# A change to a kernel

A Trainium2 kernel in raw Bass. Each change is traced through the code before it is run; then its result is given, and at the end why.

## The inputs

From the reference program:

~~~python
D_MODEL = 1024
BATCH = 1
SEQ = 128
DEPTH = 2
DEC_BATCH = 1
DEC_SEQ = 512
PAST_LEN = 128
GRID_W = 64
Q_BLOCK = 128
EPS = 1e-6
ROPE_THETA = 10000.0
H_A = 4
DH_A = 32
H_B = 4
DH_B = 64
WIN_R = 8
WIN_C = 16
H_C = 4
Q_LORA = 256
KV_LORA = 128
NOPE_C = 32
ROPE_C = 32
DV_C = 64
CONV_CH = 256
CONV_K = 31
N_BRANCH = 4
N_GROUPS = 4
EXPERTS_PER_GROUP = 4
N_EXPERTS = 16
TOP_K = 2
D_EXPERT = 256
A_QK = H_A * 2 * DH_A
A_V = H_A * 2 * DH_A
B_W = H_B * DH_B
IN_SIZES = (A_QK, A_QK, A_V, B_W, B_W, B_W, Q_LORA, KV_LORA, ROPE_C, 2 * CONV_CH)
IN_COLS = 2 * A_QK + A_V + 3 * B_W + Q_LORA + KV_LORA + ROPE_C + 2 * CONV_CH
kernel_name = 'hybrid_diffusion_prefix_step'
~~~

The reference program's inputs, by name, type and shape:

~~~text
x_prompt: float32 [1, 128, 1024]
x_sample: float32 [1, 512, 1024]
cache_a_k: float32 [1, 2, 128, 4, 64]
cache_a_v: float32 [1, 2, 128, 4, 64]
cache_b_k: float32 [1, 2, 128, 4, 64]
cache_b_v: float32 [1, 2, 128, 4, 64]
cache_c_kv: float32 [1, 2, 128, 128]
cache_c_krope: float32 [1, 2, 128, 32]
c: float32 [1, 1024]
c_ctx: float32 [1024]
norm1_g: float32 [2, 1024]
norm2_g: float32 [2, 1024]
w_ada: float32 [2, 1024, 6144]
b_ada: float32 [2, 6144]
w_in: float32 [2, 1024, 2464]
a_lambda: float32 [2, 4, 32]
a_subln_g: float32 [2, 64]
a_wo: float32 [2, 256, 1024]
b_rpb: float32 [2, 4, 15, 31]
b_wo: float32 [2, 256, 1024]
c_q_norm_g: float32 [2, 256]
c_kv_norm_g: float32 [2, 128]
c_wuq: float32 [2, 256, 256]
c_wukv: float32 [2, 128, 384]
c_wo: float32 [2, 256, 1024]
d_conv_w: float32 [2, 31, 256]
d_conv_b: float32 [2, 256]
d_ln_g: float32 [2, 256]
d_ln_b: float32 [2, 256]
d_wo: float32 [2, 256, 1024]
w_gate: float32 [2, 1024, 4096]
b_gate: float32 [2, 4096]
w_out: float32 [2, 1024, 1024]
moe_w_group: float32 [2, 1024, 4]
moe_b_group: float32 [2, 4]
moe_w_expert: float32 [2, 1024, 16]
moe_b_expert: float32 [2, 16]
moe_w1: float32 [2, 16, 1024, 512]
moe_w2: float32 [2, 16, 256, 1024]
final_norm_g: float32 [1024]
~~~

## The kernel

This version passes the check below. Parts that the changes do not touch are left out, as marked.

~~~python
import math
from contextlib import ExitStack
import concourse.bass as bass
import numpy as np
from concourse import mybir
F32 = mybir.dt.float32
F16 = mybir.dt.float16
BF16 = mybir.dt.bfloat16
I32 = mybir.dt.int32
ALU = mybir.AluOpType
ACT = mybir.ActivationFunctionType
AX_X = mybir.AxisListType.X
ds = bass.ds
P = 128
LAYERS = 2
D = 1024
# ... lines 17 to 31 left out
ADA_UNITS = 6 * D // 512
# ... lines 33 to 51 left out
class Signal:
    def __init__(self, sem, per_layer, before=0):
        self.sem, self.per_layer, self.before = sem, per_layer, before
    def __call__(self, layer, n):
        return self.sem, layer * self.per_layer + (self.before + n)
def build(nc, t):
    ctx = ExitStack()
    with ctx:
        def sb(name, shape, dt=F32):
            return ctx.enter_context(nc.sbuf_tensor(name, shape, dt))
        def sig(name, per_layer=0, before=0):
            return Signal(ctx.enter_context(nc.semaphore(name)), per_layer, before)
# ... lines 64 to 70 left out
        wf = [sb(f"wf{j}", [P, 2048]) for j in range(2)]
        whi = [sb(f"whi{j}", [P, 2048], F16) for j in range(2)]
        wlo = [sb(f"wlo{j}", [P, 2048], F16) for j in range(2)]
        arena = sb("arena", [P, 23072])
        scratch = sb("scratch", [P, 4098])
        bias = sb("bias", [P, HEADS, 14, GRID_W])
        rsb = sb("rsb", [P, TOK])
        zhi = rsb[:, :].bitcast(F16).rearrange("p (c n) -> p c n", c=2)
        zlo = sb("zlo", [P, 2, TOK], F16)
        ident = sb("ident", [P, P])
        ones = sb("ones", [P, P])
        cosb = sb("cosb", [P, TILES - 1, 32])
        sinb = sb("sinb", [P, TILES - 1, 32])
        band = sb("band", [31, 207], BF16)
        prow = arena[0:PC_N, 22400:22528]
        pcol = sb("pcol", [P, PC_N])
        cwrow = arena[0:CONV_K, 22528:22784]
        cw = sb("cw", [P, 2, CONV_K])
        rowg = sb("rowg", [P, 64 + 256 + 128])
        lamc = sb("lamc", [P, 2])
        lamt = sb("lamt", [P, 72])
        wr = sb("wr", [P, KC, 20])
        rbias = sb("rbias", [20, 1])
        gfin = sb("gfin", [P, KC])
        scf = sb("scf", [P, KC, 2])
        csel = sb("csel", [P, 2])
        ada = sb("ada", [P, 6 * KC, 2])
        gs = sb("gs", [P, 2, KC, 2])
        stat = sb("stat", [P, 3, MAPS])
        cfa = sb("cfa", [P, 2, 4])
        cstat = sb("cstat", [P, 3, 10])
        ostat = sb("ostat", [P, 3, 4])
        epsc = sb("epsc", [P, 1])
        wuf = arena[:, 21504:22400]
        lamv = arena[:, 22784:22912].rearrange("p (a n) -> p a n", a=4)
        rprow = arena[0:60, 22976:23007]
# ... lines 107 to 109 left out
        maskb = arena[:, 22912:22976]
        bandf = scratch[0:31, 1700:1907]
        crow = scratch[0:3 * KC, 1910:2038]
        wuhi = sb("wuhi", [P, 2 * 256 + 384], F16)
        wulo = sb("wulo", [P, 2 * 256 + 384], F16)
        PS = ctx.enter_context(nc.psum_tensor("PS", [P, 4, 1024], F32))
        g_rows = nc.dram_tensor("g_rows", [KC, P, 4, TOK], F32, kind="Internal").ap()
        mod_rows = nc.dram_tensor("mod_rows", [1, 4136], F32, kind="Internal").ap()
        proj = arena[:, 0:TILES * TOKCOLS].rearrange("p (t n) -> p t n", t=TILES)
        AR = TILES * TOKCOLS * 2
        ab = arena[:, :].bitcast(F16)
# ... lines 121 to 130 left out
        otok = arena[:, 5120:6656].rearrange("p (s n) -> p s n", s=2)
        wohi = ab[:, AR:AR + 8192].rearrange("p (b c n) -> p b c n", b=4, c=2)
        wolo = ab[:, AR + 18432:AR + 26624].rearrange("p (b c n) -> p b c n", b=4, c=2)
        wox = [arena[:, 6656:8704], bias[:, :, :, :].rearrange("p h r c -> p (h r c)")[:, 0:2048]]
        mhi, mlo = hhi, hlo
        mwa = [arena[:, 2048 * n:2048 * (n + 1)] for n in range(4)]
        mpt = [arena[:, 8192 + 1024 * n:8192 + 1024 * (n + 1)].bitcast(F16) for n in range(8)]
        mwf = mwa[0:3] + [wf[0][:, :], wf[1][:, :], mwa[3]]
        mwhi = mpt[0:3] + [whi[0][:, :], whi[1][:, :], mpt[3]]
        mwlo = mpt[4:7] + [wlo[0][:, :], wlo[1][:, :], mpt[7]]
        htok = arena[:, 16384:16384 + TILES * D].rearrange("p (t n) -> p t n", t=TILES)
# ... lines 142 to 144 left out
               for n in range(4)]
        hshi, hslo = hsv[0:2], hsv[2:4]
# ... lines 147 to 157 stand in the diff
        ytok = arena[:, 0:TILES * D].rearrange("p (t n) -> p t n", t=TILES)
        xsq = scratch[:, 0:1280].rearrange("p (s n) -> p s n", s=2)
        sqt = arena[:, 13312:15360].rearrange("p (s k n) -> p s k n", s=2, k=KC)
        diag = arena[:, 15360:16000].rearrange("p (t n) -> p t n", t=TILES)
        sqy = arena[:, 5120:7168].rearrange("p (s n) -> p s n", s=2)
        gfrow = arena[:, 7168:8192]
        xraw = htok
        gsrow = biasf[:, 0:2048].rearrange("p (s n) -> p s n", s=2)
        shrow = arena[:, 21504:22528]
        shrow0 = [arena[:, 22528:23072], biasf[:, 3072:3552]]
# ... lines 168 to 193 left out
        sgs = ([vhi[:, 0, :].bitcast(F32)[:, 0:320], vlo[:, 0, :].bitcast(F32)[:, 0:320]]
               + [arena[:, o:o + 320] for o in (0, 768, 8704, 9024)])
        def sg(n):
            return sgs[n % 2 + (0 if n < 8 else 2 if n < PREP_HALVES else 4)]
        gback = [v.rearrange("p (b n) -> p b n", b=2)
                 for v in (bias[:, :, :, :].rearrange("p h r c -> p (h r c)")[:, 2048:3328], arena[:, 3840:5120],
                           arena[:, 5120:6400], arena[:, 7424:8704])]
# ... lines 201 to 224 left out
        tie = sb("tie", [P, 4])
        small = wulo[:, :].bitcast(F32)
        rk = small[:, 0:266]
        iota, before = rk[:, 0:P], rk[:, P:2 * P]
# ... lines 229 to 234 left out
        loopf = sb("loopf", [P, 3])
        loopi = sb("loopi", [P, 3], I32)
        zero1 = sb("zero1", [P, 1], I32)
# ... lines 238 to 241 left out
        def bank(n, w=512):
            return PS[:, n // 2, 512 * (n % 2):512 * (n % 2) + w]
# ... lines 244 to 249 left out
        gfin_in = Signal(gain_in.sem, 16, LAYERS * 16)
# ... lines 251 to 254 left out
        x_in = [sig(f"x_in{n}", 16) for n in range(2)]
        x_hi, x_lo = sig("x_hi", 2), sig("x_lo", 2)
# ... lines 257 to 265 stand in the diff
        x_moved = sig("x_moved")
        par_t = sig("par_t", 1)
# ... lines 268 to 287 left out
        proj_ready = sig("proj_ready", 40)
# ... lines 289 to 331 left out
        g_done = sig("g_done", HALVES)
# ... lines 333 to 372 left out
        def passes(pe, out, st_hi, st_lo, mv_hi, mv_lo, first, last):
            for n, (st, mv) in enumerate(((st_hi, mv_hi), (st_hi, mv_lo), (st_lo, mv_hi))):
                ins = pe.matmul(out, st, mv, start=first and n == 0, stop=last and n == 2)
            return ins
        def passes640(pe, pair, st_hi, st_lo, mv_hi, mv_lo, first, last):
            for n, (st, mv) in enumerate(((st_hi, mv_hi), (st_hi, mv_lo), (st_lo, mv_hi))):
                for a, b in SEG:
                    ins = pe.matmul(pr(pair)[:, a:b], st, mv[:, a:b], start=first and n == 0, stop=last and n == 2)
            return ins
        def ran_before(eng):
            b, ran = (eng.value_load(loopi[0:1, n:n + 1], min_val=0, max_val=LAYERS * (PAIRS + 1)) for n in (0, 2))
# ... lines 384 to 401 left out
            done = GATE_SETS[g].stop
# ... lines 403 to 413 stand in the diff
            return [i // KC for i in GATE_SETS.get(g, ()) if i % KC == KC - 1]
        def keytile(tile):
            return tile if tile else 5
        def params_load(eng, l):
            for dst, src in (
# ... lines 419 to 436 left out
            ):
                eng.dma_start(dst, src).then_inc(params_in.sem, 16)
        @block.sync
        def _(sp):
            for dst, src in ((ident[:, :], t["k_ident"]),
# ... lines 442 to 445 left out
                sp.dma_start(dst, src).then_inc(consts_in.sem, 16)
            for tile in range(TILES):
                src = t["x_prompt"][0] if tile == 0 else t["x_sample"][0, P * (tile - 1):P * tile, :]
                sp.dma_start(xtok[:, tile, :], src).then_inc(xs_in[tile // 2].sem, 16)
            def ada_load(layer, n):
                buf, done, _ = ada_slot(layer, n)
                if ada_free(layer, n):
                    sp.wait_ge(*ada_free(layer, n))
                u, q = divmod(n, 2)
                sp.dma_start(buf.rearrange("p (k n) -> p k n", k=4),
                             t["w_ada"][layer:layer + 1, 512 * q:512 * (q + 1), 512 * u:512 * (u + 1)]
                             .rearrange("o (k p) n -> p (o k) n", p=P)).then_inc(done.sem, 16)
            def wr_load(l):
                for dst, src in (
# ... lines 460 to 463 left out
                ):
                    sp.dma_start(dst, src).then_inc(wr_in.sem, 16)
# ... lines 466 to 472 left out
            for n in range(PRE):
                ada_load(0, n)
            for u in range(2):
                in_load(0, u)
            def late_load(l):
                sp.wait_ge(*rn_done(l, 1))
                for n in range(PRE, PRE + 5):
                    ada_load(l, n)
                wr_load(l)
            late_load(0)
            for l in range(LAYERS):
# ... lines 484 to 487 left out
                for u in range(2, IN_UNITS):
                    in_load(l, u)
                    if u == 2:
                        for dst, src in ((tie[:, :], "k_tie"), (cosb[:, :, :], "k_cos"), (sinb[:, :, :], "k_sin")):
                            sp.dma_start(dst, t[src]).then_inc(cache_in.sem, 16)
# ... lines 493 to 505 stand in the diff
                    src = t[name][:, ds(l, 1)]
                    src = src.rearrange("b o s h d -> (b o s) (h d)" if c < 4 else "b o s d -> (b o s) d")
                    off = 256 * c if c < 4 else (1024 if c == 4 else 1152)
                    sp.dma_start(cache[:, off:off + w], src).then_inc(cache_in.sem, 16)
# ... lines 510 to 520 left out
                gate_load(2)
# ... lines 522 to 524 left out
                ahead = l + 1 < LAYERS
                def gates_load(h):
                    sp.dma_start(gback[h % 4], g_rows[h // 2, :, h % 2 * 2:h % 2 * 2 + 2, :]).then_inc(g_back[h % 4].sem, 16)
                for n in range(HALVES):
# ... lines 529 to 532 left out
                    if n % 4 == 2 and 4 <= u + 3 < GATE_UNITS:
                        gate_load(u + 3)
                    if n == 3:
                        gate_load(3)
# ... lines 537 to 589 left out
                def load(e, j, q):
                    if q < 2:
                        src = t["moe_w1"][ds(l, 1), e, 512 * q:512 * (q + 1), :]
                        dst = mwf[3 * j + q].rearrange("p (k n) -> p k n", k=4)
                    else:
                        src = t["moe_w2"][ds(l, 1), e, :, :]
                        dst = mwf[3 * j + q].rearrange("p (k n) -> p k n", k=2)
                    sp.dma_start(dst, src.rearrange("o e (k p) n -> p (o e k) n", p=P)).then_inc(m_in[3 * j + q].sem, 16)
# ... lines 598 to 610 left out
                if ahead:
# ... lines 612 to 642 left out
                if ahead:
                    sp.wait_ge(mw_lo.sem, past * 2 + (p * 4 + 8))
# ... lines 645 to 654 stand in the diff
                                 ).then_inc(gfin_in.sem, 16)
                for c in range(3):
# ... lines 657 to 666 stand in the diff
                sp.wait_ge(*x_copied(0, 4 + tile + 1))
                dst = t["y_prompt"][0] if tile == 0 else t["y_sample"][0, P * (tile - 1):P * tile, :]
                sp.dma_start(dst, ytok[:, tile, :]).then_inc(own_out.sem, 16)
            sp.wait_ge(*own_out(LAYERS, TILES * 16))
        @block.tensor
        def _(pe):
# ... lines 673 to 708 left out
                                    start=True, stop=True)
                ins.then_inc(rn_done.sem, 1)
# ... lines 711 to 733 stand in the diff
                pe.wait_ge(*params_in(l, 17 * 16))
                pe.transpose(bank(5)[:, 0:PC_N], prow[:, :], ident[0:PC_N, 0:PC_N])
# ... lines 736 to 739 left out
            def bands(l, g):
                pe.wait_ge(*rp_ready(l, 1))
                if g >= 3 and (l or g < 6):
                    pe.wait_ge(*bias_ready(l, g - 2))
                for kl in range(8):
                    kc = 8 * g + kl
                    for part in range(3):
                        ins = pe.matmul(bank(band_bank(l, g))[:, kl * 60:(kl + 1) * 60], band[:, 79 - kc:207 - kc],
                                        rp[:, part, :], start=part == 0, stop=part == 2)
                ins.then_inc(band_done.sem, 1)
            ada_unit(0, 0)
            for tile in range(2):
                sum_tile(0, tile)
            ada_unit(0, 1)
# ... lines 754 to 756 left out
            ada_unit(0, 2)
            for g in range(3):
                bands(0, g)
            spread(0, 0)
            ada_unit(0, 3)
            for g in range(3, 6):
                bands(0, g)
            ada_turn(0, 3)
            pe.wait_ge(*ada_done(0, 1))
            for g in range(6, 8):
                bands(0, g)
            for l in range(LAYERS):
# ... lines 769 to 788 left out
                for u in range(2, IN_UNITS):
                    n = 256 if u < IN_UNITS - 1 else 160
                    pe.wait_ge(*w_lo(l, V_IN + u + 1))
                    for tile in range(TILES):
                        g = (u - 2) * TILES + tile
                        if g == LN_MEAN:
                            pe.wait_ge(*proj_ready(l, g - 2))
# ... lines 796 to 801 left out
                        if g == LN_VAR:
                            pe.wait_ge(*proj_ready(l, g - 2))
# ... lines 804 to 810 left out
                        elif g in (LN_MEAN + 2, LN_MEAN + 3):
                            pe.wait_ge(*zc_ready(l, 1))
                        elif g in (LN_VAR + 2, LN_VAR + 3):
                            pe.wait_ge(*zvar_ready(l, 1))
                        else:
                            pe.wait_ge(*proj_ready(l, g - 5))
                        for k in range(KC):
                            ins = passes(pe, bank(g % 6, n), hhi[:, k, tile * P:(tile + 1) * P],
                                         hlo[:, k, tile * P:(tile + 1) * P], whi[u % 2][:, k * n:(k + 1) * n],
# ... lines 820 to 828 stand in the diff
                    if k == 0:
# ... lines 830 to 836 left out
                        ins.then_inc(g_done.sem, 1)
# ... lines 838 to 845 stand in the diff
                    if n <= TILES:
                        if not own:
# ... lines 848 to 851 left out
                        for c in range(0 if own else 2, 3):
# ... lines 853 to 858 stand in the diff
                        if n >= 2:
                            pe.wait_ge(*ab_ready(l, 2 * n - 3))
                        for c in range(4):
                            ins = pe.transpose(bank(4 + 2 * (n % 2))[:, c * P:(c + 1) * P], src[:, c * P:(c + 1) * P],
                                               ident[:, :])
                        ins.then_inc(ab_t.sem, 1)
                    if own:
                        if n:
                            pe.wait_ge(*ab_ready(l, 2 * n))
                        for c in range(4):
# ... lines 869 to 876 stand in the diff
                        for c in range(0 if n <= TILES else 2, 4):
# ... lines 878 to 889 left out
                    gate(2 * n + 1)
# ... lines 891 to 893 left out
                def scores(ti, tile, hd, ms):
# ... lines 895 to 897 left out
                    part = []
                    for m in ms:
                        lo, n, c = (32 * (m % 4), 32, m // 4) if m < 8 else (64 * (m % 2), 64, (m - 8) // 2 + 2)
                        part.append((slice(lo, lo + n), c))
                    for a, b in SEG if tile else SEG[:1]:
                        for n in range(3):
                            for m, (rows, c) in zip(ms, part):
# ... lines 905 to 909 left out
                def turn(ti, tile, hd):
                    if hd < 4:
                        pe.wait_ge(*mix_ready(l, ti * 4 + hd + 1))
                        src = wmix[:, hd % 2, :]
                    else:
                        pe.wait_ge(*ex_ready(l, ti * MAPS + hd + 5))
                        src = ex[:, hd % 4, :]
# ... lines 917 to 919 left out
                    for c in range(TILES if tile else 1):
                        ins = pe.transpose(pr(2)[:, c * P:(c + 1) * P], src[:, c * P:(c + 1) * P], ident[:, :])
# ... lines 922 to 985 left out
                ahead = l + 1 < LAYERS
# ... lines 987 to 1088 left out
                if ahead:
                    params_turn(l + 1)
                down(p * 2 + 4, 0)
                if ahead:
# ... lines 1093 to 1103 stand in the diff
                        pe.wait_ge(*x2_ready(l, tile - 1))
                    elif ahead:
# ... lines 1106 to 1116 left out
                                           ident[:, :])
                    ins.then_inc(yf_done.sem, 1)
# ... lines 1119 to 1128 stand in the diff
                        else:
                            turn_final(step - 1)
        @block.scalar
        def _(act):
            params_load(act, 0)
            for tile in (0, 2, 4):
                act.wait_ge(*xt_done(0, tile + 1))
                ins = act.copy(xT[:, :, tile * P:(tile + 1) * P], PS[:, tile % 4, :].rearrange("p (k n) -> p k n", k=KC))
# ... lines 1137 to 1142 left out
            def square_tile(l, tile):
# ... lines 1144 to 1147 left out
                elif tile >= 2:
# ... lines 1149 to 1161 left out
            def modulate_one(l):
                for k in range(KC):
                    act.wait_ge(*tmp_ready(l, k + 1))
                    for s, (a, b) in enumerate(SEG):
# ... lines 1166 to 1177 stand in the diff
            def lam_exps(l):
                act.wait_ge(*lam_sum(l, 1))
# ... lines 1180 to 1182 left out
            ada_copy(0, 0)
            for tile in range(3, TILES):
                square_tile(0, tile)
            ada_copy(0, 1)
            stds(0, 0)
            ada_copy(0, 2)
# ... lines 1189 to 1195 stand in the diff
                    act.wait_ge(w_in[j].sem, l * (V_ALL // 2 * 16) + (v // 2 + 1) * 16)
                    return act.copy(whi[j][:, a:b] if dst is None else dst, wf[j][:, a:b])
                ahead = l + 1 < LAYERS
# ... lines 1199 to 1203 left out
                act.copy(wuhi[:, :], wuf[:, :]).then_inc(wu_hi.sem, 1)
# ... lines 1205 to 1210 left out
                for u in range(2, IN_UNITS):
                    n = 256 if u < IN_UNITS - 1 else 160
                    for tile in range(TILES):
# ... lines 1214 to 1221 left out
                        if g == LN_VAR + 4:
                            for c in range(2):
# ... lines 1224 to 1231 stand in the diff
                            q = 5 * (u - IN_UNITS + 2) + tile
# ... lines 1233 to 1246 stand in the diff
                        act.copy(vhi[:, 1:5, w], proj[:, 1:5, col:col + 256])
                        act.copy(vhi[:, 5, w], proj[:, 0, col:col + 256]).then_inc(v_hi.sem, 1)
                    else:
                        act.wait_ge(*cache_in(l, 9 * 16))
                        act.copy(vhi[:, 0, 0:512], cache[:, 512:1024]).then_inc(v_hi.sem, 1)
# ... lines 1252 to 1255 left out
                def gate_turn(n):
# ... lines 1257 to 1261 left out
                    act.activation(sg(n), bank(7, 320), ACT.Tanh, scale=0.5,
                                   bias=pcol[:, PC_BG + u % 4 * 8 + d:PC_BG + u % 4 * 8 + d + 1]).then_inc(g_ready.sem, 1)
# ... lines 1264 to 1269 left out
                def turned(n, br, src, ready):
                    tk = slice(n * P, (n + 1) * P)
                    act.mul(qThi[:, 2 * br:2 * br + 2, tk], src[:, 0:256].rearrange("p (c n) -> p c n", c=2), SCALE[br])
                    act.copy(kThi[:, 2 * br:2 * br + 2, cols(n)], src[:, 256:512].rearrange("p (c n) -> p c n", c=2)
                             ).then_inc(ready.sem, 1)
                for n in range(TILES + 2):
# ... lines 1276 to 1281 left out
                    if n <= TILES:
# ... lines 1283 to 1286 left out
                        act.copy(cThi[:, lo:384], bank(0)[:, lo:384]).then_inc(cT_hi.sem, 1)
# ... lines 1288 to 1291 left out
                    elif n == TILES:
                        act.wait_ge(*ab_t(l, 11))
                        act.copy(kThi[:, 0:4, cols(n)], bank(6).rearrange("p (c n) -> p c n", c=4)
# ... lines 1295 to 1299 left out
                    if n:
# ... lines 1301 to 1303 left out
                        else:
                            act.copy(kThi[:, 4:6, cols(n - 1)], bank(3)[:, 256:512].rearrange("p (c n) -> p c n", c=2)
                                     ).then_inc(c_hi.sem, 1)
                    if n <= TILES:
# ... lines 1308 to 1310 left out
                        if own:
                            act.copy(qkc[:, 0:256], bank(1, 256))
                        krope = proj[:, n, C_CKR:C_CKR + 32] if own else cache[:, 1152:1184]
                        qk = qkc[:, 256:512].rearrange("p (h n) -> p h n", h=4)
                        act.copy(qk[:, :, 0:32], kv[:, :, 0:32])
                        act.copy(qk[:, :, 32:64], krope.rearrange("p (o n) -> p o n", o=1).to_broadcast([P, 4, 32]))
                        act.copy(vhi[:, kt, 512:768].rearrange("p (h n) -> p h n", h=4), kv[:, :, 32:96]
# ... lines 1318 to 1349 left out
                def weights_turned(g):
# ... lines 1351 to 1355 left out
                    act.copy(pthi[:, hd % 2, 0:nk], pr(2)[:, 0:nk]).then_inc(pt_hi.sem, 1)
                for g in range(0, HEADS_ALL + 4):
# ... lines 1358 to 1386 left out
                    if HEADS_ALL <= g < HEADS_ALL + 2:
                        b = g - HEADS_ALL
                        act.wait_ge(*x_in[b](l, 16))
                        act.copy(wohi[:, 2 + b, :, :].rearrange("p k n -> p (k n)"), wox[b]).then_inc(x_hi.sem, 1)
# ... lines 1391 to 1404 left out
                def part_high(c, j, ci, q, first=False):
# ... lines 1406 to 1408 left out
                    act.copy(mwhi[3 * j + q], mwf[3 * j + q]).then_inc(mw_hi.sem, 1)
# ... lines 1410 to 1425 left out
                def rows_high(c, j, first=False):
# ... lines 1427 to 1429 left out
                    act.copy(hshi[j], PS[:, 0, :].rearrange("p (k n) -> p k n", k=KC)).then_inc(hs_hi.sem, 1)
# ... lines 1431 to 1441 left out
                def rows_back(c, j, ci):
                    act.wait_ge(my_done.sem, past + (c + 2))
                    act.wait_ge(y_out[j].sem, (ran if j else b) * 16 + (ci * 16 + 16))
                    act.copy(ybuf[j], PS[:, 3, :]).then_inc(my_ready.sem, 1)
# ... lines 1446 to 1473 left out
                if ahead:
                    lam_exps(l + 1)
                rows_back(p * 2 + 4, 0, p + 2)
# ... lines 1477 to 1492 stand in the diff
                        tile = step - 2
# ... lines 1494 to 1496 left out
                        act.wait_ge(*sq_ready(LAYERS, tile + 1))
# ... lines 1498 to 1500 left out
        def _(pool):
            for l in range(LAYERS):
                def low(count, j, dst=None, n=2048, piece=1024):
                    pool.wait_ge(w_hi.sem, count)
                    hi = (whi[j] if dst is None else dst[0])[:, 0:n]
                    lo = (wlo[j] if dst is None else dst[1])[:, 0:n]
# ... lines 1507 to 1514 left out
                for n in range(1, TILES):
                    if n >= 3:
                        low(l * V_ALL + (V_GATE + n - 1), (n - 2) % 2)
                    if n == 1:
                        pool.wait_ge(*proj_ready(l, 40))
# ... lines 1520 to 1587 left out
        def _(dve):
# ... lines 1589 to 1614 left out
            dve.tensor_copy(scp[0][:, :, 0:2], scf[:, :, :]).then_inc(cond_wide.sem, 1)
# ... lines 1616 to 1623 left out
            def norm(l):
# ... lines 1625 to 1636 left out
                for k in range(KC):
                    dve.wait_ge(*hf_ready(l, k + 1))
                    for s, (a, b) in enumerate(SEG):
                        ins = dve.scalar_tensor_tensor(out=hlo[:, k, a:b], in0=tmp4[:, k % 4, a:b], scalar=ada[:, k, s:s + 1],
# ... lines 1641 to 1644 left out
            def bc(ap, shape):
                return ap.to_broadcast(shape)
# ... lines 1647 to 1657 left out
            def params(l):
                dve.wait_ge(*par_t(l, 1))
                dve.tensor_copy(rpf[:, :], bank(5)[0:31, 168:228])
                dve.tensor_copy(pcol[:, 0:PC_BG], bank(5)[:, 0:PC_BG])
                dve.drain()
                dve.tensor_copy(rp[:, 0, :], rpf[:, :])
                dve.tensor_scalar(pcol[:, PC_BG:PC_CB], bank(5)[:, PC_BG:PC_CB], 0.5, None, ALU.mult)
                dve.drain()
                dve.tensor_tensor(rpd[:, :], rpf[:, :], rp[:, 0, :], ALU.subtract)
                dve.tensor_copy(pcol[:, PC_CB:PC_N], bank(5)[:, PC_CB:PC_N])
# ... lines 1668 to 1681 left out
            def lam_last(l):
                dve.wait_ge(*lam_exp(l, 1))
                dve.tensor_tensor(lamt[:, 68:69], lamt[:, 67:68], lamt[:, 66:67], ALU.subtract)
# ... lines 1685 to 1694 stand in the diff
                                         in1=bc(pcol[:, g:g + 8].rearrange("p (k o) -> p k o", o=1), [P, 8, 2]),
                                         op0=ALU.add, op1=ALU.mult).then_inc(ada_ready.sem, 1)
            def band_add(l, g):
                dve.wait_ge(*band_done(l, g + 1))
                for half in range(2):
                    ps = slice(64 * half, 64 * half + 64)
                    src = bank(band_bank(l, g), 480)[ps, :].rearrange("p (k h r) -> p h r k", k=8, h=4)
                    m = maskb[ps, 8 * g:8 * g + 8].rearrange("p (a b k) -> p a b k", a=1, b=1)
                    ins = dve.tensor_tensor(bias[ps, :, :, 8 * g:8 * g + 8], src[:, :, 1 - half:15 - half, :],
                                            bc(m, [64, 4, 14, 8]), ALU.add)
# ... lines 1705 to 1723 left out
            modulation(0, 0)
            dve.drain()
            for l in range(LAYERS):
# ... lines 1727 to 1734 left out
                if l:
                    dve.memset(scp[0], 0.0)
                dve.wait_ge(*wu_hi(l, 1))
                dve.tensor_tensor(wulo[:, :], wuf[:, :], wuhi[:, :], ALU.subtract).then_inc(wu_ready.sem, 1)
                if l:
                    dve.drain()
                    dve.tensor_copy(scp[0][:, :, 0:2], scf[:, :, :]).then_inc(cond_wide.sem, 1)
# ... lines 1742 to 1750 left out
                for k in range(CONV_K):
                    dve.drain()
                    for c in range(2):
                        if k == 0:
                            dve.tensor_scalar(zacc[:, c, :], zpad[:, c, 0:NZ], cw[:, c, 0:1],
                                              pcol[:, PC_CB + c:PC_CB + c + 1], ALU.mult, ALU.add)
# ... lines 1757 to 1783 left out
                dve.wait_ge(*proj_ready(l, 40))
# ... lines 1785 to 1789 left out
                def values_low(part):
                    dve.wait_ge(*v_hi(l, part + 1))
                    if part < 2:
                        col, w = (C_AV, C_BV)[part], slice(256 * part, 256 * part + 256)
# ... lines 1794 to 1799 left out
                def rotate(v, tile):
# ... lines 1801 to 1803 left out
                    dve.tensor_tensor(r1, v, bc(c, [P, 8, 32]), ALU.mult)
                    for half in range(2):
                        for a in range(2):
                            o = 16 * a + 8 * half
                            i = 16 * a + 8 * (1 - half)
                            dve.tensor_tensor(r2[:, :, o:o + 8], v[:, :, i:i + 8],
                                              bc(sinb[:, tile - 1:tile, o:o + 8], [P, 8, 8]), ALU.mult)
# ... lines 1811 to 1815 left out
                def turned(n, br, src, ready):
                    tk = slice(n * P, (n + 1) * P)
                    b2 = slice(2 * br, 2 * br + 2)
                    dve.scalar_tensor_tensor(out=qTlo[:, b2, tk], in0=src[:, 0:256].rearrange("p (c n) -> p c n", c=2),
                                             scalar=SCALE[br], in1=qThi[:, b2, tk], op0=ALU.mult, op1=ALU.subtract)
                    dve.tensor_tensor(kTlo[:, b2, cols(n)], src[:, 256:512].rearrange("p (c n) -> p c n", c=2),
                                      kThi[:, b2, cols(n)], ALU.subtract).then_inc(ready.sem, 1)
                def normed(n):
# ... lines 1824 to 1832 left out
                                                       scalar=cstat[:, 2, 5:6], in1=rowg[:, 320:448],
                                                       op0=ALU.mult, op1=ALU.mult)
# ... lines 1835 to 1843 stand in the diff
                        dve.tensor_tensor(cTlo[:, lo:384], bank(0)[:, lo:384], cThi[:, lo:384], ALU.subtract
                                          ).then_inc(cT_ready.sem, 1)
# ... lines 1846 to 1849 left out
                    elif n == TILES:
                        dve.wait_ge(*ab_hi(l, 11))
                        dve.tensor_tensor(kTlo[:, 0:4, cols(n)], bank(6).rearrange("p (c n) -> p c n", c=4),
                                          kThi[:, 0:4, cols(n)], ALU.subtract).then_inc(ab_ready.sem, 1)
                    if n:
                        dve.wait_ge(*c_hi(l, n))
                        if n <= TILES:
                            turned(n - 1, 2, bank(3), c_ready)
# ... lines 1858 to 1874 left out
                    elif n + 1 == TILES:
# ... lines 1876 to 1878 left out
                def wo_low(b):
# ... lines 1880 to 1884 left out
                    src = wf[b] if b < 2 else wox[b - 2]
                    dve.tensor_tensor(whole[1][:, 640:2048], src[:, 640:2048], whole[0][:, 640:2048], ALU.subtract
# ... lines 1887 to 2029 left out
                if l + 1 < LAYERS:
                    dve.memset(scp[l + 1], 0.0)
                    dve.drain()
                    dve.tensor_copy(scp[l + 1][:, :, 0:2], scf[:, :, :]).then_inc(cond_wide.sem, 1)
# ... lines 2034 to 2263 left out
                def final_rows(tile):
                    dve.wait_ge(*std_ready(LAYERS, tile + 1))
# ... lines 2266 to 2341 left out
~~~

## The check

Each version is built for the chip and then run in the instruction-level simulator with its race detector on. The run must end, and the outputs must be finite and agree with the reference within bounds. A version can fail by a data race, a semaphore race, a deadlock, NaN or inf, wrong values, a read of memory that it has not written, or a refusal by the build. The simulator fills memory that was never written with NaN and refuses most reads of bytes that still belong to an earlier tile.

## Change 1, to the kernel above

~~~diff
--- before.py
+++ after.py
@@ -147,11 +147,12 @@
         cga = htok
         cgb = hpart[:, :].rearrange("p (t n) -> p t n", t=TILES)
         biasf = bias[:, :, :, :].rearrange("p h r c -> p (h r c)")
-        awf = [[arena[:, 2048 * n:2048 * (n + 1)] for n in range(6)],
-               [mwa[3], mwa[0], mwa[1], mwa[2]]]
+        awf = [arena[:, 2048 * n:2048 * (n + 1)] for n in range(6)]
+        awe = [mwa[3], mwa[0], mwa[1], mwa[2]]
         awl = [arena[:, o:o + 2048] for o in (9760, 13312, 15360, 17408, 19456)]
         acp = [arena[:, 12288:12800], rsb[:, 0:512]]
-        adan = [arena[:, 13056:13152], scratch[:, 3840:3936]]
+        adan0 = arena[:, 13056:13088]
+        adan1 = sb("adan1", [P, 16])
         scp = [v.rearrange("p (k n) -> p k n", k=KC) for v in (arena[:, 12800:13056],
                                                                     zlo[:, :, :].rearrange("p c n -> p (c n)").bitcast(F32)[:, 0:256])]
         xtok = arena[:, 16384:16384 + TILES * D].rearrange("p (t n) -> p t n", t=TILES)
@@ -257,9 +258,9 @@
         wo_lo = sig("wo_lo", WO_UNITS, 1)
         a_in = [sig(f"a_in{n}", 64) for n in range(6)]
         cond_wide = sig("cond_wide", 1)
-        ada_used = sig("ada_used", 2 * ADA_UNITS + 2)
+        ada_used = sig("ada_used", 2 * ADA_UNITS + 3)
         ada_copied = sig("ada_copied", ADA_UNITS)
-        ada_done = sig("ada_done", 2)
+        ada_done = sig("ada_done", 1)
         set_ready = sig("set_ready")
         xt_done = sig("xt_done")
         x_copied = sig("x_copied")
@@ -403,11 +404,27 @@
         GATE_SETS[HEADS_ALL + 4] = range(done, HALVES * KC)
         PRE = 8
         def ada_slot(layer, n):
-            slots = awf[layer] if n < PRE else awl
-            return slots[(n if n < PRE else n - PRE) % len(slots)], a_in[n % 6], 16 * (n // 6 + 1)
+            if n >= PRE:
+                buf = awl[(n - PRE) % 5]
+            elif layer == 0:
+                buf = awf[n % 6]
+            else:
+                buf = awl[(2 * ADA_UNITS - PRE + n) % 5] if n < 4 else awe[n - 4]
+            return buf, a_in[n % 6], 16 * (n // 6 + 1)
+        def ada_half(layer, n):
+            return ada_used(layer, n + 1 + (n >= 4) + (n >= PRE))
         def ada_free(layer, n):
-            last = n - len(awf[layer]) if n < PRE else n - 5 if n >= PRE + 5 else max(5, n - 6)
-            return None if last < 0 else ada_used(layer, last + 1 + (last >= PRE))
+            if n >= PRE:
+                return ada_half(layer, n - 5 if n >= PRE + 5 else max(5, n - 6))
+            if layer == 0:
+                return ada_half(0, n - 6) if n >= 6 else None
+            return ada_half(0, 2 * ADA_UNITS - 5 + n) if n < 4 else None
+        def units_after(layer, u):
+            if layer + 1 < LAYERS:
+                return (4, 5) if u == 2 else (u + 3,)
+            return (u + 2,) if u < 8 else ()
+        def tail_units(layer):
+            return ((layer + 1, 0), (layer + 1, 1)) if layer + 1 < LAYERS else ((layer, 10), (layer, 11))
         def band_bank(l, g):
             return g if l == 0 and g >= 6 else 1 + l + g % 3
         def gate_ends(g):
@@ -493,13 +510,19 @@
                     if u >= 4:
                         for n in range(PRE + 2 * u - 3, min(PRE + 2 * u - 1, 2 * ADA_UNITS)):
                             ada_load(l, n)
+                if l + 1 < LAYERS:
+                    for n in range(2):
+                        ada_load(l + 1, n)
                 def gate_load(v):
                     d2, b = divmod(v, 4)
                     free(V_GATE + v)
                     sp.dma_start(wf[v % 2][:, :].rearrange("p (k n) -> p k n", k=KC),
                                  wcols(t["w_gate"], b * D + 256 * d2)).then_inc(w_in[v % 2].sem, 16)
-                for v in range(2):
-                    gate_load(v)
+                gate_load(0)
+                if l + 1 < LAYERS:
+                    for n in range(2, 4):
+                        ada_load(l + 1, n)
+                gate_load(1)
                 sp.wait_ge(*z_split(l, 1))
                 for c, (name, w) in enumerate((("cache_a_k", 256), ("cache_b_k", 256), ("cache_a_v", 256),
                                                ("cache_b_v", 256), ("cache_c_kv", 128), ("cache_c_krope", 32))):
@@ -645,10 +668,10 @@
                     for u in range(2):
                         in_load(l + 1, u)
                     sp.wait_ge(mw_lo2.sem, past + (p * 2 + 4))
-                    ada_load(l + 1, 0)
+                    ada_load(l + 1, 4)
                     for n in range(1, 3):
                         sp.wait_ge(mw_lo.sem, past * 2 + (p * 4 + (8 + n)))
-                        ada_load(l + 1, n)
+                        ada_load(l + 1, 4 + n)
                 if not ahead:
                     sp.wait_ge(mw_lo2.sem, past + (p * 2 + 4))
                     sp.dma_start(gfrow, t["final_norm_g"].rearrange("(o n) -> o n", o=1).partition_broadcast(P)
@@ -657,10 +680,8 @@
                     store(p * 2 + (c + 2), c % 2, p * (2 * P) + (c + 2) * P)
                     if ahead and c == 0:
                         sp.wait_ge(mw_lo2.sem, past + (p * 2 + 5))
-                        ada_load(l + 1, 3)
+                        ada_load(l + 1, 7)
                 if ahead:
-                    for n in range(4, PRE):
-                        ada_load(l + 1, n)
                     late_load(l + 1)
             sp.wait_ge(*own_out(LAYERS - 1, 6 * 16))
             for tile in range(TILES):
@@ -711,23 +732,24 @@
             def ada_turn(layer, u):
                 pe.wait_ge(*ada_copied(layer, u + 1))
                 for c in range(4):
-                    ins = pe.matmul(bank(7)[:, 8 * u + 2 * c:8 * u + 2 * c + 2], acp[layer if u < 4 else 0][:, c * P:(c + 1) * P], csel[:, :],
+                    a = 320 + 8 * u + 2 * c
+                    ins = pe.matmul(bank(7)[:, a:a + 2], acp[layer if u in (2, 3) else 0][:, c * P:(c + 1) * P], csel[:, :],
                                     start=True, stop=True)
-                if u in (3, ADA_UNITS - 1):
+                if u in (1, 3, ADA_UNITS - 1):
                     ins.then_inc(ada_used.sem, 1)
             def ada_unit(layer, u):
-                if u == 0:
+                if (layer, u) in ((0, 0), (1, 2)):
                     pe.wait_ge(*cond_wide(layer, 1))
                 elif u == 4:
                     pe.wait_ge(*cond_wide(2 * layer, 1))
-                else:
+                elif u:
                     ada_turn(layer, u - 1)
                 for q in range(2):
                     buf, done, count = ada_slot(layer, 2 * u + q)
                     pe.wait_ge(*done(layer, count))
                     w = buf.rearrange("p (k n) -> p k n", k=4)
                     for i in range(4):
-                        ins = pe.matmul(bank(6)[32 * i:32 * i + 32, :], scp[layer if u < 4 else 0][:, 4 * q + i, :], w[:, i, :], start=q == 0,
+                        ins = pe.matmul(bank(6)[32 * i:32 * i + 32, :], scp[layer if u in (2, 3) else 0][:, 4 * q + i, :], w[:, i, :], start=q == 0,
                                         stop=q == 1)
                     ins.then_inc(ada_used.sem, 1)
             def params_turn(l):
@@ -820,9 +842,12 @@
                                          wlo[u % 2][:, k * n:(k + 1) * n], k == 0, k == KC - 1)
                         ins.then_inc(proj_done.sem, 1)
                     if u < IN_UNITS - 1:
-                        for unit in (4, 5) if u == 2 else (u + 3,):
+                        for unit in units_after(l, u):
                             ada_unit(l, unit)
-                ada_turn(l, ADA_UNITS - 1)
+                tail = tail_units(l)
+                if l + 1 < LAYERS:
+                    ada_turn(l, ADA_UNITS - 1)
+                ada_unit(*tail[0])
                 def gate_set(i):
                     n, k = divmod(i, KC)
                     u, c, th = n // 4, n // 2 % 2, n % 2
@@ -838,8 +863,9 @@
                 def gate(n):
                     for i in range(KC * n, KC * n + KC):
                         gate_set(i)
+                gate(0)
+                ada_unit(*tail[1])
                 pe.wait_ge(*wu_ready(l, 1))
-                pe.wait_ge(*ada_done(l, 2))
                 pe.wait_ge(*proj_ready(l, 40))
                 for n in range(TILES + 2):
                     own = n < TILES
@@ -853,6 +879,8 @@
                             src = cn[:, c * P:(c + 1) * P] if own else cache[:, 1024:1152]
                             ins = pe.transpose(bank(0)[:, c * P:(c + 1) * P], src, ident[:, :])
                         ins.then_inc(cn_t.sem, 1)
+                        if n == 0:
+                            ada_turn(*tail[1])
                         src = cache[:, 0:512] if not own else (roped if n else proj[:, 0, 0:512])
                         if own and n:
                             pe.wait_ge(*roped_ready(l, n))
@@ -869,8 +897,8 @@
                             ins = pe.transpose(bank(5)[:, c * P:(c + 1) * P],
                                                proj[:, n, C_BQ + c * P:C_BQ + (c + 1) * P], ident[:, :])
                         ins.then_inc(ab_t.sem, 1)
-                    gate(2 * n)
                     if n:
+                        gate(2 * n)
                         pe.wait_ge(*qkc_ready(l, n))
                         if n >= 2:
                             pe.wait_ge(*c_ready(l, n - 1))
@@ -1093,11 +1121,13 @@
                     for g in range(3):
                         bands(l + 1, g)
                     pe.wait_ge(my_ready.sem, past + (p * 2 + 6))
-                    for u in range(2):
-                        ada_unit(l + 1, u)
-                    for g in range(3, 8):
+                    ada_unit(l + 1, 2)
+                    for g in range(3, 6):
                         bands(l + 1, g)
-                    ada_unit(l + 1, 2)
+                    ada_unit(l + 1, 3)
+                    for g in range(6, 8):
+                        bands(l + 1, g)
+                    ada_turn(l + 1, 3)
                 def turn_rows_back(tile):
                     pe.wait_ge(*comb_ready(l, tile + 1))
                     if tile >= 2:
@@ -1119,10 +1149,6 @@
                 for step in range(TILES + 1):
                     if step < TILES:
                         turn_rows_back(step)
-                    if ahead and step == 1:
-                        ada_unit(l + 1, 3)
-                    if ahead and step == 2:
-                        ada_turn(l + 1, 3)
                     if step >= 1:
                         if ahead:
                             sum_tile(l + 1, step - 1)
@@ -1166,12 +1192,8 @@
                         ins = act.activation(hhi[:, k, a:b], tmp4[:, k % 4, a:b], ACT.Identity, bias=ada[:, k, s:s + 1])
                     ins.then_inc(hf_ready.sem, 1)
             def ada_copy(layer, u):
-                act.wait_ge(*ada_used(layer, 2 * u + 2 + (u >= 4)))
-                act.copy(acp[layer if u < 4 else 0], bank(6)).then_inc(ada_copied.sem, 1)
-            def ada_keep(layer, part):
-                a, b = ((0, 32), (32, 96))[part]
-                act.wait_ge(*ada_used(layer, (9, 2 * ADA_UNITS + 2)[part]))
-                act.copy(adan[0 if part else layer][:, a:b], bank(7)[:, a:b]).then_inc(ada_done.sem, 1)
+                act.wait_ge(*ada_half(layer, 2 * u + 1))
+                act.copy(acp[layer if u in (2, 3) else 0], bank(6)).then_inc(ada_copied.sem, 1)
             def in_high(l, u):
                 act.wait_ge(*w_in[u % 2](l, (u // 2 + 1) * 16))
                 act.copy(whi[u % 2][:, :], wf[u % 2][:, :]).then_inc(w_hi.sem, 1)
@@ -1189,7 +1211,8 @@
             lam_exps(0)
             in_high(0, 0)
             ada_copy(0, 3)
-            ada_keep(0, 0)
+            act.wait_ge(*ada_used(0, 10))
+            act.copy(adan0, bank(7)[:, 320:352]).then_inc(ada_done.sem, 1)
             in_high(0, 1)
             for l in range(LAYERS):
                 def high(v, j, a=0, b=2048, dst=None):
@@ -1224,8 +1247,8 @@
                                 act.wait_ge(*zn_ready(l, c + 1))
                                 act.activation(zs[:, c, :], zc[:, c, :], ACT.Silu, bias=pcol[:, PC_LB + c:PC_LB + c + 1],
                                                scale=pcol[:, PC_LG + c:PC_LG + c + 1]).then_inc(zs_ready.sem, 1)
-                        if tile == 1 and u >= 3:
-                            ada_copy(l, u + 2)
+                        if tile == 1 and u >= 3 and units_after(l, u - 1):
+                            ada_copy(l, units_after(l, u - 1)[-1])
                         act.wait_ge(*proj_done(l, g + 1))
                         if u >= IN_UNITS - 2:
                             w = (256, 128)[u - IN_UNITS + 2]
@@ -1233,14 +1256,15 @@
                             act.activation(bank(g % 6)[:, 256:256 + w], bank(g % 6, w), ACT.Square, accum_out=cstat[:, 2, q:q + 1])
                         act.copy(proj[:, tile, 256 * (u - 2):256 * (u - 2) + n], bank(g % 6, n)
                                  ).then_inc(proj_ready.sem, 1)
-                    if u == 2:
+                    if u == 2 and len(units_after(l, u)) > 1:
                         ada_copy(l, 4)
                     if u + 2 <= IN_UNITS:
                         high(V_IN + u + 2, u % 2, 0, KC * 160 if u + 2 == IN_UNITS - 1 else 2048).then_inc(w_hi.sem, 1)
-                ada_keep(l, 1)
                 act.wait_ge(*cv_var(l, 1))
                 act.activation(cstat[:, 1, :], cstat[:, 0, :], ACT.Sqrt).then_inc(cv_std.sem, 1)
+                ada_copy(*tail_units(l)[0])
                 high(V_GATE + 1, 1).then_inc(w_hi.sem, 1)
+                ada_copy(*tail_units(l)[1])
                 def values_high(part):
                     if part < 2:
                         col, w = (C_AV, C_BV)[part], slice(256 * part, 256 * part + 256)
@@ -1477,16 +1501,12 @@
                 act.activation(stat[:, 2, 15:16], epsc[:, :], ACT.Sqrt)
                 if ahead:
                     for u in range(2):
-                        ada_copy(l + 1, u)
                         in_high(l + 1, u)
+                        ada_copy(l + 1, u + 2)
                 for step in range(TILES + 4):
                     if step < TILES:
                         act.wait_ge(*cg_in[step](l, 32))
                         act.mul(cga[:, step, :], cga[:, step, :], rcol[:, 5, step:step + 1]).then_inc(ca_ready.sem, 1)
-                    if ahead and step < 2:
-                        ada_copy(l + 1, step + 2)
-                    if ahead and step == 3:
-                        ada_keep(l + 1, 0)
                     if ahead and 0 <= step - 2 < TILES:
                         square_tile(l + 1, step - 2)
                     if not ahead and 0 <= step - 2 < TILES:
@@ -1685,10 +1705,16 @@
                 dve.drain()
                 dve.tensor_tensor(lamt[:, 69:70], lamt[:, 68:69], lamc[:, 0:1], ALU.subtract)
             def modulation(l, n):
-                dve.wait_ge(*ada_done(l, n + 1))
-                a, b = ((0, 16), (16, 48))[n]
-                dve.tensor_tensor(ada[:, a:b, :], adan[0 if n else l][:, 2 * a:2 * b].rearrange("p (k s) -> p k s", s=2),
-                                  bc(pcol[:, a:b].rearrange("p (k o) -> p k o", o=1), [P, b - a, 2]), ALU.add)
+                if n:
+                    dve.wait_ge(*ada_used(l, 2 * ADA_UNITS + 3))
+                elif l:
+                    dve.wait_ge(*ada_used(l, 10))
+                else:
+                    dve.wait_ge(*ada_done(0, 1))
+                for a, b, src in ([(16, 48, bank(7)[:, 352:416])] if n else
+                                  [(0, 8, adan1), (8, 16, bank(7)[:, 336:352])] if l else [(0, 16, adan0)]):
+                    dve.tensor_tensor(ada[:, a:b, :], src.rearrange("p (k s) -> p k s", s=2),
+                                      bc(pcol[:, a:b].rearrange("p (k o) -> p k o", o=1), [P, b - a, 2]), ALU.add)
                 dve.drain()
                 g = (PC_G1, PC_G2)[n]
                 dve.scalar_tensor_tensor(out=gs[:, n, :, :], in0=ada[:, 24 * n + 8:24 * n + 16, :], scalar=1.0,
@@ -1835,9 +1861,13 @@
                     ins.then_inc(cn_ready.sem, 1)
                 dve.drain()
                 normed(0)
-                modulation(l, 1)
                 for n in range(TILES + 2):
                     own = n < TILES
+                    if n == 1:
+                        modulation(l, 1)
+                        if l + 1 < LAYERS:
+                            dve.wait_ge(*ada_used(l + 1, 5))
+                            dve.tensor_copy(adan1[:, :], bank(7)[:, 320:336])
                     if n <= TILES:
                         dve.wait_ge(*cT_hi(l, n + 1))
                         lo = 0 if own else 256
~~~

### Trace

1. The diff, in order.
   - Slots: `awf` becomes layer 0's six arena slots. `awe` is `mwa[3], mwa[0..2]`. `adan0` is arena 13056:13088. `adan1` is a new [P,16] SBUF tensor of 64 bytes per partition.
   - `ada_used` goes from 26 to 27 per layer; `ada_done` from 2 to 1.
   - `ada_slot` and `ada_free` are rewritten; `ada_half`, `units_after` and `tail_units` are new.
   - Sync: layer 1 halves 0..3 load after the in-loads and between the gate loads; halves 4..7 take the old late places.
   - TensorE: `ada_turn` columns move by 320 in bank 7. `ada_unit` gets new gating, and the tail units move beside `gate(0)` and the n=0 transposes.
   - ScalarE: `ada_keep` is removed and the copies are re-placed.
   - VectorE: `modulation` reads bank 7 directly, at n==1, and `adan1` is copied there.

2. `ada_used` counts. A half gives one increment and `ada_turn` gives one at u in (1, 3, 11), so a layer makes 24+3 = 27, matching the constant. In layer 0, halves 0..3 give 1..4, turn 1 gives 5, halves 4..7 give 6..9, turn 3 gives 10, and half 8 gives 11. `ada_half(n)` returns n+1+(n>=4)+(n>=8): 4, 6, 9, 11 for n = 3, 4, 7, 8. Turn 1 is issued inside `ada_unit(0,2)` before its halves, so the order agrees. Turn 11 gives 27.

3. Layer interleave. Are layer 1's increments above 27 made only after layer 0's 27? With l=0, `units_after` gives (4,5) at u=2 and then u+3 for 3, 4, ... while `u < IN_UNITS - 1`. Projection columns are 256*3 + 768 + 256+128+32+512 = 2464, nine full units plus 160, so IN_UNITS with the two convolution units first is 10 (units 2..9: 2464-512 = 1952 = 7*256+160). Thus u=2..8 gives 4, 5, 6, ..., 11. Then comes `ada_turn(0,11)` → 27, then `ada_unit(1,0)` → 28, 29 and `ada_unit(1,1)` → 30, 31 after `gate(0)`, then `ada_turn(1,1)` → 32 = 27+5. The VectorE wait `ada_used(l + 1, 5)` is 32. The count holds.

4. Layer 1, where l+1 is not below LAYERS: u=2..7 gives units 4..9, and u=8 gives (). The tail is (1,10), (1,11). `ada_unit(1,4)` waits cond_wide(2, 1) = 3. Increments to `cond_wide` are the initial one, the one in `if l:` of layer 1 and the one under `l + 1 < LAYERS`. The order is initial 1, layer 0 `scp[1]` 2, layer 1 `scp[0]` 3. `ada_unit(1,2)` waits cond_wide(1,1) = 2. Both fit.

5. Which `scp` do units (1,0) and (1,1) read? `scp[layer if u in (2, 3) else 0]` gives scp[0], arena 12800:13056, filled for layer 0. It must survive through the layer 0 tail. Layer 0 units 4..11 used scp[0] already, and unit 11 was issued at u=8. `acp[0]` is arena 12288:12800. The tail extends these lives past `proj_ready` 40, that of `acp[0]` into the n=0 step. `proj` takes TILES*TOKCOLS = 5*1952 = 9760 columns (awl starts at 9760), so AR is 19520 halves. The arena above 9760 is then awl[0] 9760:11808, a gap 11808:12288, `acp[0]`, `scp[0]`, `adan0` to 13088, then awl[1] from 13312. Later tenants are qThi, kThi, vhi and similar, whose definitions are left out.

6. When do those tenants arrive? `turned(0,...)` on ScalarE writes qThi and kThi after `ab_t`, which TensorE increments after the n=0 transposes. `ada_turn(*tail[1])` sits after `cn_t` but before the `ab_t` transposes, so its reads of `acp[0]` are issued before `ab_t` fires. The Trainium skill's TensorE page says matmuls complete in program order, so the reads end first. The ScalarE copies of `vhi` follow `ada_copy(*tail[1])`, which waits for unit (1,1)'s halves, so `scp[0]` and the two slots are read by then. Writes to `cThi` follow `cn_t`, which follows unit (1,1) on TensorE but precedes the turn; whether `cThi` covers 12288:12800 lies in left-out lines. In layer 1 the same shape holds with (1,11).

7. Slots for layer 1 halves 0..3: `awl[(24-8+n) % 5]` = awl[1], [2], [3], [4], at 13312, 15360, 17408 and 19456. Layer 0's halves 8..23 use awl[(n-8)%5]; half 20 used awl[2], 21 awl[3], 22 awl[4], 23 awl[0], 19 awl[1]. `ada_free` gives `ada_half(0, 19+n)`: half 19 for awl[1], 20 for awl[2], 21, 22. Each agrees. awl[4] ends at 21504, where `wuf` begins, so there is no overlap.

8. Who takes these slots next? The cache loads follow on sync after `z_split`, and `cache` may alias the arena; its address is left out. ScalarE and VectorE writes to vhi/vlo/kT follow `v_hi` or `ab_t`. `sg(n)` includes `vhi[:, 0, :]` and `vlo[:, 0, :]`, written by `gate_turn` for gate 0, a Tanh ScalarE issues after `ada_copy(*tail[1])` in the printed order. `normed(0)` on VectorE may write `cn` before the tail finishes; its place is left out too.

9. DMA counts: a_in[n%6] in layer 1: halves 0..3 raise a_in[0..3] to 64+16. Layer 0 raises each four times: 24/6 = 4, so 64. `done(1, 16)` is 80. Halves 4 and 5 use a_in[4], a_in[5]; 6 and 7 use a_in[0], [1] with count 32 → 96. The DMA for half 6 is issued after half 0 was consumed at length, so there is no two-in-flight ambiguity. Halves 0..3 are issued after layer 0's halves 18..21 on the same semaphores have been waited for? Half 0's `ada_free` waits half 19 used, which implies 18 used. Half 3 waits half 22, above 21. Closed.

10. Deadlock on sync: halves 0, 1 wait halves 19, 20 of layer 0, which TensorE makes at u=6 (unit 9) and u=7 (unit 10). Sync has then issued every in-load. Halves 2, 3 wait halves 21, 22 at unit 10 and unit 11 (u=8), before in-unit 9, whose weights are already loaded. `gate_load(0)` waits `free(V_GATE)`, which needs earlier in-units. No cycle appears. Loading of layer 0 halves 8..23 at u>=4: pairs PRE+2u-3 up to u=9 give 23. These precede the new loads.

11. Bank 6 exchange: unit (1,0) writes bank 6 after unit 11 was copied? `ada_turn(0,11)` waits `ada_copied` 12. Unit (1,1) runs `ada_turn(1,0)` first, which waits 13. After unit (1,1), the n=0 `ab_t` transposes use `bank(4)`, since 4+2*(0%2)=4, and `bank(5)`. n=1 uses bank 6 after the turn has waited for copy 14. On entry, unit (1,0) on bank 6: projections use banks 0..5. ScalarE order: `ada_copy(0,11)`. At u=9, `units_after(0, 8)[-1]` is 11, copied at tile 1; copies then 4, 5 (u=2 end gives 4; u=3 gives units_after(2)[-1] = 5), consistent. Layer 1: u=3 gives unit 4, ... u=8 gives units_after(7) = 9; u=9 gives () skipped; then 10, 11 in the tail. `len(...)>1` skips the extra. Unit (1,10) is entered through `ada_turn(1,9)`. Closed.

12. Bank 7 columns: gate output is `bank(7, 320)`, columns 0..319, and ada now sits at 320..415. A `start` in a gate group clears written bits over the bank but not data, as the Trainium skill's PSUM page states, and every ada column is a one-matmul group. Does an ada `start` fall inside an open gate group? `gate(0)` completes before unit (1,1) and its turn 0. Turns are whole and `gate(n)` is whole, so no group is open across. Bank conflict: `ada_turn` writes bank 7 while ScalarE reads bank 7 in `gate_turn(0)`. `gate(0)` now precedes `ada_unit(*tail[1])`, whose `ada_turn(tail[0])` waits `ada_copied` for tail[0]; ScalarE issues that copy before gate_turn(0). `ada_turn(*tail[1])` at n=0 waits the tail[1] copy, also issued before the printed `gate_turn`. So can TensorE's turn write bank 7 while ScalarE runs `gate_turn(0)`'s Tanh? The Tanh waits `g_done`, already fired after `gate(0)`, and is held only by ScalarE work before it (such as the cT copy, which waits `cn_t`, when it stands inside the loop).

13. The position of `gate_turn(0)` decides. ScalarE's n=0 body prints left-out lines, then the cT copy, which waits `cn_t`, then the n==TILES branch, then left-out lines. `cn_t` fires just before `ada_turn(*tail[1])` is issued, so the cT copy starts alongside it. The following `turned(0, 0...)` needs `ab_t`, after the turn. If Tanh follows an `ab_t` wait it is ordered behind the turn; the TensorE `gate(0)` formerly stood after both `ab_t` increments, so the matching ScalarE place is plausibly after `turned`. Closed on that shape.

14. VectorE reads of bank 7 at n==1: `modulation` waits 27 in layer 0, then reads 352..415, and `adan1` reads 320..335 after 32. TensorE meanwhile may run `gate(1)`, at the end of n=0, writing bank 7 columns 0..319. `gate_set` for half 1 waits for `g_ready` of half 0 (left out), a ScalarE event. Nothing printed makes `gate(1)` wait for the VectorE read. VectorE reaches n==1 after its n=0 work: cT subtraction after `cT_hi`, then `ab_ready`. TensorE at the end of n=0 waits for neither of these printed: `if n:` guards `ab_ready` and `gate(2 * n)`; then `gate(2 * n + 1)` runs. Is bank 7 protected otherwise? Between the `n >= 2` wait and `gate(2n+1)` lines 878 to 889 are left out, and for n=0 they include the kv matmul, which reads `cTlo` and so waits `cT_ready`. That orders VectorE only to its cT step, before n==1. So `gate(1)` can write bank 7 while VectorE reads it: same bank, all quadrants, which the PSUM page calls a collision whatever the columns.

15. Does another reader order close it? ScalarE's Tanh of `bank(7, 320)` and VectorE's read of columns 352..415 are likewise on one bank with no wait between them. If `gate(1)` comes after `modulation`, a wait on a semaphore VectorE raises after it would be needed: candidates are `ab_ready` for n=1 (raised later at n==1) and `qkc`/`c_ready`. TensorE waits `ab_ready(l, 2 * n)` at n=1, after `gate(1)`. No printed line orders the pair at n=0. The removed `pe.wait_ge(*ada_done(l, 2))` was the wait that used to keep gates off bank 7 until it had been copied out.

16. Forecast: the counts, slots and loads hold. The exposed access is VectorE's direct bank 7 read at n==1 against TensorE's gate writes and ScalarE's Tanh reads in that bank, after the `ada_done` wait was dropped. A hidden wait could order them in the left-out `gate_set` lines, which are unchanged. A data race in PSUM is the expected first failure.

Verdict before the run: it fails with a data race (chance of passing: 38 in 100).

### Result

The version failed with a data race.

~~~text
PsumBankConflict: PSUM bank conflict (core 0): DVE READ(PS) and the earlier PE WRITE(PS) both use PSUM bank 7, partitions 0-31, and nothing orders them: the earlier instruction is PE instruction #1640 and engine DVE is only synchronized with PE instructions through #1616.
Prior Instruction I-3402 :  PE Matmult out=[dt.float32@PS_set+3584:[[4096, 128], [1, 320]]] in=[dt.float16@hpart_set+4800:[[10240, 128], [1, 320]], dt.float16@wlo0_set+1792:[[2048, 128], [1, 128]]] start_tensor_calc=False stop_tensor_calc=True tile_size=(128, 128) tile_position=(0, 0)  update:S[g_done]++1
Current Instruction I-18950 : DVE TensorTensor wait:S[ada_used]>=27 out=[dt.float32@ada_set+32:[[96, 128], [1, 64]]] in=[dt.float32@PS_set+3936:[[4096, 128], [1, 64]], dt.float32@pcol_set+16:[[102, 128], [1, 32], [0, 2]]] op=AluOpType.add 
~~~

## Trying a fix

Step 14 found this fault. The message's `ada_used`>=27 read of columns 352..415 is `modulation(0, 1)`; PE #1640 is the last matmul of `gate(1)`, and DVE is ordered only through #1616. The `adan1` copy carries the same slip, and both reads also meet ScalarE's Tanh.

~~~diff
--- before.py
+++ after.py
@@ -916,4 +916,6 @@
                         passes(pe, bank(2, 384), cThi[:, 256:384], cTlo[:, 256:384], wuhi[:, 512:896], wulo[:, 512:896],
                                True, True).then_inc(up_done.sem, 1)
+                    if n == 0:
+                        pe.wait_ge(*ada_done(l, 2))
                     gate(2 * n + 1)
                 pe.wait_ge(*ab_ready(l, 11))
@@ -1310,4 +1312,12 @@
                         lo = 0 if own else 256
                         act.copy(cThi[:, lo:384], bank(0)[:, lo:384]).then_inc(cT_hi.sem, 1)
+                        if n == 0:
+                            if l + 1 < LAYERS:
+                                act.wait_ge(*ada_used(l + 1, 5))
+                                act.copy(adan1[:, :], bank(7)[:, 320:336])
+                            else:
+                                act.wait_ge(*ada_used(l, 2 * ADA_UNITS + 3))
+                            act.copy(ada[:, 16:48, :], bank(7)[:, 352:416].rearrange("p (k s) -> p k s", s=2)
+                                     ).then_inc(ada_done.sem, 1)
                     if own:
                         for br in range(2):
@@ -1707,10 +1717,10 @@
             def modulation(l, n):
                 if n:
-                    dve.wait_ge(*ada_used(l, 2 * ADA_UNITS + 3))
+                    dve.wait_ge(*ada_done(l, 2))
                 elif l:
                     dve.wait_ge(*ada_used(l, 10))
                 else:
                     dve.wait_ge(*ada_done(0, 1))
-                for a, b, src in ([(16, 48, bank(7)[:, 352:416])] if n else
+                for a, b, src in ([(16, 48, ada[:, 16:48, :].rearrange("p k s -> p (k s)"))] if n else
                                   [(0, 8, adan1), (8, 16, bank(7)[:, 336:352])] if l else [(0, 16, adan0)]):
                     dve.tensor_tensor(ada[:, a:b, :], src.rearrange("p (k s) -> p k s", s=2),
@@ -1866,7 +1876,4 @@
                     if n == 1:
                         modulation(l, 1)
-                        if l + 1 < LAYERS:
-                            dve.wait_ge(*ada_used(l + 1, 5))
-                            dve.tensor_copy(adan1[:, :], bank(7)[:, 320:336])
                     if n <= TILES:
                         dve.wait_ge(*cT_hi(l, n + 1))
~~~

ScalarE, which also runs the Tanh, now takes both reads; `gate(1)` waits for them through `ada_done`, which reaches 1, 2, 3 and matches `ada_done(l, 2)`. The turn it waits for precedes `gate(1)`, so no cycle shows. The copy lands in `ada`, so no SBUF is added. Risks are left-out readers of old `ada` values in layer 1, and the longer lives of `acp[0]`, `scp[0]` and the `awl` slots, which the first fault may have hidden. Chance of passing: 72 in 100.

The patched version passed the check.

The run confirms that ordering these reads removes the race; the patched version was not run on a chip. It does not show that the Tanh pair was a second fault. The patch cures the fault: ScalarE copies both ranges, and `gate(1)` waits for `ada_done`. It gives up VectorE's direct bank 7 reads at n==1 and brings back a ScalarE copy. `modulation(1, 0)` still reads bank 7 directly, and passed.

## Why change 1 failed

The checker's message shows the rule for this pair: a TensorE write and a VectorE read in one PSUM bank and quadrant need an order, even at different columns. Before the change, `ada_keep(l, 1)` and `pe.wait_ge(*ada_done(l, 2))` supplied it.

The Trainium skill's PSUM page reports collision errors and wrong reads for a TensorE write beside a VectorE read in one bank and quadrant, even at disjoint columns, and collision errors for every pairing of two different engines there, read against read included. A chip is exposed whenever the two overlap in time; not run.

The trace in hindsight. The forecast was right, by the real cause. Steps 14 and 15 decided it: `gate(1)` has no wait on the VectorE read, and the removed `ada_done` wait had kept gates off bank 7.

Step 10 is false at "Loading of layer 0 halves 8..23 at u>=4": `late_load` brings 8..12, and u = 4 starts at PRE + 5 = 13. Its conclusion stands. Step 8 is wrong on one view: `gate_turn(0)` writes `sg(0)`, which is the `vhi` view alone, and the `vlo` view is `sg(1)`, written for half 1; that write comes later still, so its order holds. The ScalarE copies that raise `v_hi` are already put after the reads of the slots by `ada_copy(*tail[1])`, as step 6 says.

Step 13 closed on "plausibly after `turned`", a guess about left-out lines, and step 14's `cT_ready` wait is also inferred. Steps 6 and 8 left aliases open. The passing run met no fault at these places, but it does not show which left-out lines protect them. Step 15's second pair, Tanh against the VectorE read, is not named by the message; the patched version lacks it at n==1, because there ScalarE itself copies the columns and `modulation(l, 1)` reads `ada`.

To carry over. When a change removes a copy out of PSUM and lets the consumer read the bank directly, check that every access by another engine to the same bank and quadrants, read or write, at any columns, is ordered before or after the new read. The removed copy's semaphore may have been what ordered the later writes, as `ada_done` was here.
